# Two-layer transformer forward pass with latent attention, dilated attention and routed experts

A Trainium2 kernel in Tile, and a series of changes to it. Each change is traced through the code, then its result is given.

The residual `h` for 256 tokens stays in SBUF through an MLA layer with a dense FFN and a dilated-attention layer with eight routed experts. `Stream.load` brings weights by sync-queue DMA into slots listed in `S.free`, `split` turns each piece into float32r high and low halves, and `mm3` adds three TensorE products in one of eight one-slot PSUM bank tags. Projections call `S.take()` in the order in which the tiles were added, and queued `bg` steps fill the gaps between pieces. Each expert serves 128 token slots; `rest_of_experts`, under `tc.If(many > P)`, handles overflow with plain float32 loops. Tile dependencies and slot releases order the engines, and `final_half` prepares the last norm of `h` in tiles kept in `fin`, for the closing loop to scale and output.

## The inputs

The reference program's inputs, by name, type and shape:

~~~text
x: float32 [1, 256, 1024]
positions: int32 [1, 256]
norm_attn: float32 [2, 1024]
norm_ffn: float32 [2, 1024]
mla_w_down: float32 [1, 1024, 672]
mla_q_norm: float32 [1, 384]
mla_w_uq: float32 [1, 384, 1536]
mla_kv_norm: float32 [1, 256]
mla_w_ukv: float32 [1, 256, 2048]
mla_w_o: float32 [1, 1024, 1024]
dsw_kv_norm: float32 [1024]
dsw_w_kv: float32 [1024, 6144]
dsw_w_q: float32 [1, 1024, 3072]
dsw_w_o: float32 [1, 1024, 1024]
ffn_w_gate: float32 [1, 1024, 2816]
ffn_w_up: float32 [1, 1024, 2816]
ffn_w_down: float32 [1, 2816, 1024]
moe_router: float32 [1, 1024, 8]
moe_w_gate: float32 [1, 8, 1024, 3584]
moe_w_up: float32 [1, 8, 1024, 3584]
moe_w_down: float32 [1, 8, 3584, 1024]
final_norm: float32 [1024]
~~~

## The kernel

This version passes the check below. Parts that the changes do not touch are left out, as marked.

~~~python
import math
from collections import deque
from contextlib import ExitStack
import numpy as np
import concourse.bass as bass
import concourse.bacc as bacc
import concourse.tile as tile
from concourse import mybir
F32 = mybir.dt.float32
F32R = mybir.dt.float32r
BF16 = mybir.dt.bfloat16
I32 = mybir.dt.int32
AF = mybir.ActivationFunctionType
OP = mybir.AluOpType
AX = mybir.AxisListType
PSUM = bass.MemoryType.PSUM
P = 128
T = 256
NT = T // P
D = 1024
KD = D // P
EPS = 1e-6
THETA = 500000.0
NEG = -1e30
MLA_H, NOPE, ROPE, VD = 16, 64, 32, 64
QL, KVL = 384, 256
BR = ((128, 1), (512, 4), (2048, 16))
NBR, DH, HD, ROT = 3, 16, 64, 16
DK = T + P
FFN = 2816
FCH = [512] * 5 + [256]
FK = FFN // P
NE, ED = 8, 3584
EC = ED // 512
C_ID = 0
C_IOTA = 128
C_TIE = C_IOTA + 128
C_FREQ = C_TIE + 64
C_ROW = C_FREQ + 2
C_N = C_ROW + 1
HALVES = (slice(0, 512), slice(512, 1024))
def _constants():
# ... lines 43 to 48 left out
    for tt in range(NT):
        q = tok[tt * P:(tt + 1) * P]
        key = np.concatenate([np.tile(tok, (P, 1)), np.tile(q.reshape(2, 64).repeat(64, 0), (1, 2))], 1)
# ... lines 52 to 60 left out
    c[:, C_TIE:C_TIE + 64] = np.where(e[None] < e[:, None], 0.0, np.finfo(np.float32).tiny).reshape(1, 64)
    for j, (half, groups) in enumerate(((ROPE // 2, (0, ROPE // 2)), (ROT // 2, (0,)))):
        f = np.power(np.float32(THETA), -np.arange(half, dtype=np.float32) * np.float32(1.0 / half))
        for s in range(0, P, 64):
            for g in groups:
                c[s + g:s + g + half, C_FREQ + j] = -f
                c[s + 32 + g:s + 32 + g + half, C_FREQ + j] = f
    return c, m
RS, PS = 2048, 1024
RAW, RAW_MORE, HL = 5, 6, 5
WARM = 16
FTAIL = 4
class Stream:
    def __init__(self, nc):
        self.nc = nc
        self.tiles, self.pieces = [], []
        self.free = deque()
        self.raw, self.left = {}, {}
        self.n_dma = self.n_split = self.n_taken = 0
        self.ready = deque()
        self.halves = None
    def add(self, src, ks, n):
        i = len(self.tiles)
        self.tiles.append((src, sum(ks) * n))
        at = 0
        for k in ks:
            self.pieces.append((i, at, k, n))
            at += k * n
        self.left[i] = len(ks)
    def add_raw(self, pool, n, tag="raw"):
        self.free.extend([(pool, tag)] * n)
        self.load()
    def load(self):
        while self.n_dma < len(self.tiles) and self.free:
            src, n = self.tiles[self.n_dma]
            pool = self.free.popleft()
            t = pool[0].tile([P, RS], F32, name="raw", tag=pool[1])
            self.nc.sync.dma_start(t[:, :n], src)
            self.raw[self.n_dma] = (t, pool)
            self.n_dma += 1
    def split(self):
        if self.n_split >= len(self.pieces):
            return False
        i, at, k, n = self.pieces[self.n_split]
        if i not in self.raw:
            return False
        t, pool = self.raw[i]
        s = k * n
        wh = self.halves.tile([P, PS], F32R, name="wh")
        wl = self.halves.tile([P, PS], F32R, name="wl")
# ... lines 111 to 115 left out
        if not self.left[i]:
            del self.raw[i]
            self.free.append(pool)
            self.load()
        return True
    def take(self):
        self.n_taken += 1
        while self.n_split < self.n_taken + HL - 2 and self.split():
            pass
        _, _, k, n = self.pieces[self.n_taken - 1]
        wh, wl = self.ready.popleft()
        return wh[:, :k * n].rearrange("p (k n) -> p k n", k=k), wl[:, :k * n].rearrange("p (k n) -> p k n", k=k), k
def rest_of_experts(nc, tc, a, h, x, over, psum, sb, ident):
    V, A, PE = nc.vector, nc.scalar, nc.tensor
    xT = sb.tile([P, KD, T], F32, name="xT")
    for tt in range(NT):
        for j in range(2):
            b = psum.tile([P, 512], F32, name="b4", tag="b4")
            for k in range(4):
                PE.transpose(b[:, k * P:(k + 1) * P], x[:, tt, (4 * j + k) * P:(4 * j + k + 1) * P], ident)
            V.tensor_copy(xT[:, 4 * j:4 * j + 4, tt * P:(tt + 1) * P], b.rearrange("p (k t) -> p k t", k=4))
    for e in range(NE):
        with tc.For_i(0, EC) as c:
            w = {}
            for nm in ("moe_gate", "moe_up", "moe_down"):
                w[nm] = sb.tile([P, 2, RS], F32, name=nm)
                nc.sync.dma_start(w[nm], a[nm][e, bass.ds(c, 1)].rearrange("c t p n -> p (c t) n"))
                w[nm] = w[nm].rearrange("p t n -> p (t n)")
            for tt in range(NT):
                ps = []
                for i, nm in enumerate(("moe_gate", "moe_up")):
                    b = psum.tile([P, 512], F32, name=f"b{i}", tag=f"b{i}")
                    for k in range(KD):
                        PE.matmul(b, xT[:, k, tt * P:(tt + 1) * P], w[nm][:, k * 512:(k + 1) * 512], start=k == 0, stop=k == KD - 1)
                    ps.append(b)
                sg = sb.tile([P, 512], F32, name="sg")
                A.activation(sg, ps[0], AF.Silu)
                V.tensor_mul(sg, ps[1], sg)
                b = psum.tile([P, 512], F32, name="b2", tag="b2")
                for k in range(4):
                    PE.transpose(b[:, k * P:(k + 1) * P], sg[:, k * P:(k + 1) * P], ident)
                hT = sb.tile([P, 512], F32, name="hT")
                A.copy(hT, b)
                for n in range(2):
                    b = psum.tile([P, 512], F32, name="b3", tag="b3")
                    for k in range(4):
                        PE.matmul(b, hT[:, k * P:(k + 1) * P], w["moe_down"][:, (4 * n + k) * 512:(4 * n + k + 1) * 512],
                                  start=k == 0, stop=k == 3)
                    y = h[:, tt, n * 512:(n + 1) * 512]
                    V.scalar_tensor_tensor(y, b, over[:, tt, e:e + 1], y, op0=OP.mult, op1=OP.add)
def build(nc, tc, ctx, a, out):
    def pool(stack, name, bufs=1, space=None):
        kw = {} if space is None else {"space": space}
        return stack.enter_context(tc.tile_pool(name=name, bufs=bufs, reuse_waits="tile", **kw))
    const = pool(ctx, "const")
    psum = pool(ctx, "psum", 1, PSUM)
    state = pool(ctx, "state")
    gains = pool(ctx, "gains")
    tiny = pool(ctx, "tiny", 3)
    V, A, G, PE = nc.vector, nc.scalar, nc.gpsimd, nc.tensor
    S = Stream(nc)
    def add_tiles(w, n):
        per, m = w.shape[2] // n, PS // n
        for t in range(w.shape[0]):
            S.add(w[t], [min(m, per - i) for i in range(0, per, m)], n)
# ... lines 181 to 190 left out
    for n in FCH:
        for w in ("ffn_gate", "ffn_up"):
            add_tiles(a[w][t:t + KD * n // RS], n)
        t += KD * n // RS
    add_tiles(a["ffn_down"], D)
    for g in range(8):
# ... lines 197 to 200 left out
    for i, (e, c) in enumerate(order):
        add_tiles(a["moe_gate"][e, c], 512)
        add_tiles(a["moe_up"][e, c], 512)
        if i:
            add_tiles(a["moe_down"][order[i - 1]], 512)
    w = a["moe_down"][order[-1]]
    add_tiles(w[:1], 512)
    for i in range(2):
        S.add(w[1, :, i * D:(i + 1) * D], [2], 512)
    raw = pool(ctx, "raw", RAW)
    S.halves = pool(ctx, "halves", HL)
    late = pool(ctx, "raw_late", 2)
    xt_pool = pool(ctx, "xt", 1)
    mla = ExitStack()
    mw = pool(mla, "mla_work")
    h = state.tile([P, NT, D], F32, name="h")
    xs = a["x"].rearrange("(t p) d -> p t d", p=P)
    cst = const.tile([P, C_N], F32, name="cst")
    def gain(name, pl=None, tag=None):
        src = a["gain_" + name]
        t = gains.tile([P, D], F32, name="gain") if pl is None else pl.tile([P, src.shape[0]], F32, name=tag or "gain_" + name)
        n = src.shape[0]
        nc.sync.dma_start(t[:, :n], bass.AP(tensor=src.tensor, offset=src.offset, ap=[[0, P], [1, n]]))
        return t
    nc.sync.dma_start(h[:, 0], xs[:, 0])
    nc.sync.dma_start(cst[:, :P], a["cst"][:, :P])
    gT = mw.tile([P, KD], F32, name="gT")
    nc.sync.dma_start(gT, a["gains_T"][:, :KD])
    gT2 = const.tile([P, 2, KD], F32, name="gT2")
    S.add_raw(raw, 2)
    nc.sync.dma_start(h[:, 1], xs[:, 1])
    nc.sync.dma_start(cst[:, P:], a["cst"][:, P:])
    S.add_raw(raw, 1)
    def positions(j, work):
        t = work.tile([P, T], I32, name="pos")
        src = a["positions"]
        nc.sync.dma_start(t, bass.AP(tensor=src.tensor, offset=src.offset + j * T, ap=[[0, P], [1, T]]))
        return t
    pos = positions(0, mw)
    nc.sync.dma_start(gT2.rearrange("p g k -> p (g k)"), a["gains_T"][:, KD:])
    S.add_raw(raw, RAW - 3)
    rt = const.tile([P, KD, 2 * NE], F32R, name="rt")
    ident = cst[:, C_ID:C_ID + P]
    iota = cst[:, C_IOTA:C_IOTA + P]
    half = const.tile([P, 2], F32, name="half")
    V.memset(half, -0.5)
    def bank(i, w=512):
        return psum.tile([P, 512], F32, name=f"b{i}", tag=f"b{i}")
    def mm3(o, xh, xl, wh, wl, start, stop):
        PE.matmul(o, xl, wh, start=start, stop=False)
        PE.matmul(o, xh, wh, start=False, stop=False)
        PE.matmul(o, xh, wl, start=False, stop=stop)
    def split_to(hi, lo, src):
        return A.copy(hi, src), V.tensor_sub(lo, src, hi.bitcast(F32))
    def rms(src, n, junk, eps):
        ssq = tiny.tile([P, 1], F32, name="ssq")
        A.activation(junk, src, AF.Square, accum_out=ssq)
        ms = tiny.tile([P, 1], F32, name="ms")
        V.tensor_scalar(ms, ssq, 1.0 / n, eps, op0=OP.mult, op1=OP.add)
        r = tiny.tile([P, 1], F32, name="r")
        G.tensor_tensor(r, ms, half[:, :1], op=OP.pow)
        return r
    def scaled(o, src, r, g):
        V.scalar_tensor_tensor(o, src, r, g, op0=OP.mult, op1=OP.mult)
    def to_halves(x, hi, lo, tt, classes=1):
        n = P // classes
        if classes == 1:
            hi, lo = (t[:, :, tt * n:(tt + 1) * n] for t in (hi, lo))
        else:
            hi, lo = (t.rearrange("p k (c i) -> p k c i", c=classes)[..., tt * n:(tt + 1) * n] for t in (hi, lo))
            x = x.rearrange("p k (i c) -> p k c i", c=classes)
        return split_to(hi, lo, x)
    def to_T(src, xh, xl, tt, banks):
        for j, b in enumerate(banks):
            for k in range(4):
                PE.transpose(b[:, k * P:(k + 1) * P], src[:, (4 * j + k) * P:(4 * j + k + 1) * P], ident)
            ks = slice(4 * j, 4 * j + 4)
            to_halves(b.rearrange("p (k t) -> p k t", k=4), xh[:, ks], xl[:, ks], tt)
    def mean(ssq):
        ms = tiny.tile([P, 1], F32, name="ms")
        V.scalar_tensor_tensor(ms, ssq[:, :1], EPS, ssq[:, 1:], op0=OP.add, op1=OP.add)
        return ms
    def root(ms):
        r = tiny.tile([P, 1], F32, name="r")
        G.tensor_tensor(r, ms, half[:, :1], op=OP.pow)
        return r
    def square_of_h(tt, n, junk, ssq):
        A.activation(junk, h[:, tt, HALVES[n]], AF.Square, scale=1.0 / 32, accum_out=ssq[:, n:n + 1])
    def mean_of_h(tt, junks):
        ssq = tiny.tile([P, 2], F32, name="ssq2")
        for n, junk in enumerate(junks):
            square_of_h(tt, n, junk, ssq)
        return mean(ssq)
    def rms_of_h(tt, junk):
        return root(mean_of_h(tt, [junk[:, cols] for cols in HALVES]))
    def norm_T(g, dst, banks):
        with tc.high_priority():
            xn = xt_pool.tile([P, NT, D], F32, name="xn", tag="o")
            for tt in range(NT):
                r = rms_of_h(tt, xn[:, tt])
                for cols in HALVES:
                    scaled(xn[:, tt, cols], h[:, tt, cols], r, g[:, cols])
                to_T(xn[:, tt], *dst, tt, [bank(b) for b in banks[tt]])
    def gained_T(gains, banks, classes=1):
        x = xt_pool.tile([P, NT, KD, P], F32, name="xn", tag="o")
        parts = []
        with tc.high_priority():
            for tt in range(NT):
                for j, b in enumerate(banks[tt]):
                    b = bank(b)
                    for k in range(4):
                        PE.transpose(b[:, k * P:(k + 1) * P], h[:, tt, (4 * j + k) * P:(4 * j + k + 1) * P], ident)
                    parts.append((tt, slice(4 * j, 4 * j + 4), b.rearrange("p (k t) -> p k t", k=4)))
        after = ()
        for g, dst in gains:
            with ExitStack() as order:
                if after:
                    for i in after:
                        order.enter_context(tc.issue_after(i.ins))
                else:
                    order.enter_context(tc.high_priority())
                for tt, ks, b in parts:
                    V.tensor_mul(x[:, tt, ks], b, g[:, ks, None].to_broadcast([P, 4, P]))
                    after = to_halves(x[:, tt, ks], *(d[:, ks] for d in dst), tt, classes)
    def xt(name):
        return tuple(xt_pool.tile([P, KD, T], F32R, name=f"{name}{s}", tag=f"xa{s}") for s in "hl")
    def natural(x, k, tt):
        return x[:, k, tt * P:(tt + 1) * P]
    def of_halves(x, k, tt):
        return natural(x[k // 4], k % 4, tt)
    def proj(outs, xh, xl, kk, n, step=None, of=natural):
        c = 0
        while c < kk:
            wh, wl, k = S.take()
            for tt in range(NT):
                for i in range(k):
                    mm3(outs[tt][:, :n], of(xh, c + i, tt), of(xl, c + i, tt), wh[:, i], wl[:, i], c + i == 0, c + i == kk - 1)
            c += k
            if step:
                step()
    def proj_T(banks, xh, xl, kk, n, step=None, taken=()):
        c, m = 0, n // P
        taken = deque(taken)
        while c < kk:
            wh, wl, k = taken.popleft() if taken else S.take()
            for j in range(m):
                o = banks[j // 2][:, j % 2 * T:j % 2 * T + T]
# ... lines 348 to 357 left out
    def out_proj(oh, ol, kk, banks, tail, step):
        ws = []
        for c in range(kk):
            step(c)
            wh, wl, _ = S.take()
            ws.append((c, wh, wl))
            if c < kk - tail:
                out_mm(oh, ol, kk, banks, ws, range(NT))
                ws = []
        for tt in range(NT):
            for n in range(2):
                out_mm(oh, ol, kk, banks, ws, [tt], [n])
                with tc.high_priority():
                    V.tensor_add(h[:, tt, n * 512:(n + 1) * 512], banks[tt][n], h[:, tt, n * 512:(n + 1) * 512])
    def out_mm(oh, ol, kk, banks, ws, tts, ns=range(2)):
        for c, wh, wl in ws:
            for tt in tts:
                for n in ns:
                    mm3(banks[tt][n], oh[:, c, tt * P:(tt + 1) * P], ol[:, c, tt * P:(tt + 1) * P],
                        wh[:, 0, n * 512:(n + 1) * 512], wl[:, 0, n * 512:(n + 1) * 512], c == 0, c == kk - 1)
    bg = deque()
    def run(n=1):
        while bg and n > 0:
            bg.popleft()()
            n -= 1
    def swapped(o, src):
        for r in range(0, P, 32):
            A.copy(o[r:r + 32], src[r ^ 32:(r ^ 32) + 32])
    zero = mw.tile([P, 512], BF16, name="zero")
    V.memset(zero, 0.0)
    b = bank(7)
    for _ in range(WARM):
        PE.matmul(b, zero[:, :P], zero, start=True, stop=True)
    x0 = xt("x0")
    gained_T([(gT, x0)], ((4, 5), (6, 7)))
    junk = mw.tile([P, 512], F32, name="junk")
    r0, eps0 = [], []
    for tt in range(NT):
        ms = mean_of_h(tt, [junk, junk])
        eps0.append(mw.tile([P, 1], F32, name=f"eps{tt}"))
        V.tensor_scalar(eps0[tt], ms, EPS, None, op0=OP.mult)
        r0.append(root(ms))
    g_lora = gain("lora", mw)
    causal = mw.tile([P, T], F32, name="causal")
    nc.sync.dma_start(causal, a["masks"][:, :T])
    def angles(j, pos, co, si, work):
        ang = work.tile([P, T], F32, name="ang")
        ki = work.tile([P, T], I32, name="ki")
        kf = work.tile([P, T], F32, name="kf")
# ... lines 407 to 418 left out
    acos = mw.tile([P, T], F32, name="acos")
    asin = mw.tile([P, T], F32, name="asin")
    krp = mw.tile([P, NT, P], F32, name="krp")
    G.memset(krp, 0.0)
    kT2 = [mw.tile([P, 4, T], F32, name=f"kT{i}") for i in range(2)]
    cT = late.tile([P, RS], F32R, name="raw").rearrange("p (k t) -> p k t", k=KD)
    cqT = cT[:, :3], cT[:, 3:6]
    cT = late.tile([P, RS], F32R, name="raw").rearrange("p (k t) -> p k t", k=KD)
    ckvT = cT[:, :2], cT[:, 2:4]
    bq = [bank(0), bank(1)]
    proj(bq, *x0, KD, QL)
    angles(0, pos, acos, asin, mw)
    bkv = [bank(2), bank(3)]
    def lora(src, n, g, dst, b, tt):
        cn = mw.tile([P, QL], F32, name="cn", bufs=2)
        with tc.high_priority():
            r = rms(src, n, cn[:, :n], eps0[tt])
            scaled(cn[:, :n], src, r, g)
        return lambda: lora_T(cn, n, dst, b, tt)
    def lora_T(cn, n, dst, b, tt):
        k = n // P
        with tc.high_priority():
            for i in range(k):
                PE.transpose(b[:, i * P:(i + 1) * P], cn[:, i * P:(i + 1) * P], ident)
            split_to(dst[0][:, :, tt * P:(tt + 1) * P], dst[1][:, :, tt * P:(tt + 1) * P],
                     b[:, :n].rearrange("p (k t) -> p k t", k=k))
# ... lines 445 to 456 left out
    def mla_turned(dsts, src):
        t = mw.tile([P, T], F32, name="turn", bufs=2)
        u = mw.tile([P, T], F32, name="turnu", bufs=2)
        swapped(u, src)
        V.tensor_mul(t, src, acos)
        V.tensor_mul(u, u, asin)
        for rows, dst in zip((slice(0, 64), slice(64, P)), dsts):
            V.tensor_add(dst, *(x[rows, None].to_broadcast([64, dst.shape[1], T]) for x in (t, u)))
    def keys_turned():
        b = bank(5)
        for tt in range(NT):
            PE.transpose(b[:, tt * P:(tt + 1) * P], krp[:, tt], ident)
        mla_turned([kT2[0][64:, j::2] for j in range(2)], b[:, :T])
        G.tensor_copy(kT2[1][64:], kT2[0][64:])
    bg.append(keys_turned)
    pj = [0]
    def next_bank():
        pj[0] = (pj[0] + 1) % 4
        return bank((0, 1, 2, 4)[pj[0]])
    oTh, oTl = (mw.tile([P, KD, T], F32R, name=f"oT{s}") for s in "hl")
    mla_scale = 1.0 / math.sqrt(NOPE + ROPE)
    qTs, kTs, vs = {}, {}, {}
    def softmax(pt, src, mask, scale, neg, sm):
        V.tensor_tensor_reduce(pt, src, mask, scale=-scale, scalar=1e30, op0=OP.add, op1=OP.min, accum_out=neg)
        A.activation(pt, pt, AF.Exp, bias=neg, scale=-1.0, accum_out=sm)
    def mla_pair(hg, pr):
        c = {}
        def scores():
# ... lines 485 to 491 left out
            neg = mw.tile([P, 4], F32, name="neg", bufs=4)
            sm = mw.tile([P, 4], F32, name="sm", bufs=4)
            pt = mw.tile([P, 2, 384], F32, name="pt", bufs=2)
            for s in range(2):
                for qt in range(NT):
                    n = (qt + 1) * P
                    m = causal[:, P:] if qt == 0 else causal
                    i = 2 * s + qt
                    softmax(pt[:, s, qt * P:qt * P + n], b[s][:, qt * P:qt * P + n], m, mla_scale,
                            neg[:, i:i + 1], sm[:, i:i + 1])
            c["pt"], c["sm"] = pt, sm
        def norm():
            rc = mw.tile([P, 4], F32, name="rc", bufs=4)
            V.reciprocal(rc, c["sm"])
            for s in range(2):
                for qt in range(NT):
                    n = (qt + 1) * P
                    i = 2 * s + qt
                    x = c["pt"][:, s, qt * P:qt * P + n]
                    V.tensor_scalar(x, x, rc[:, i:i + 1], None, op0=OP.mult)
        def trans(s):
            def go():
                b = bank(5)
                pt = c["pt"]
                for i, at in enumerate((0, 1, 2)):
                    PE.transpose(b[:, i * P:(i + 1) * P], pt[:, s, at * P:(at + 1) * P], ident)
                pT = mw.tile([P, 384], F32, name="pT", bufs=3)
                (A.copy if s else V.tensor_copy)(pT, b[:, :384])
                c[s] = pT
            return go
        def av():
            b = bank(3)
            for kt in range(NT):
                for s in range(2):
                    v = vs[hg][:, kt, 2 * pr + s]
                    if kt == 0:
                        PE.matmul(b[64 * s:64 * s + 64, :T], v, c[s][:, :T], start=True, stop=False)
                    else:
                        PE.matmul(b[64 * s:64 * s + 64, P:T], v, c[s][:, T:], start=False, stop=True)
            split_to(oTh[:, 2 * hg + pr], oTl[:, 2 * hg + pr], b[:, :T])
        return [scores, norm, trans(0), trans(1), av]
    def interleave(x, y, lag):
        o = []
        for i in range(max(len(x), len(y) + lag)):
            if i < len(x):
                o.append(x[i])
            if 0 <= i - lag < len(y):
                o.append(y[i - lag])
        return o
    for hg in range(4):
        qb = [next_bank(), next_bank()]
        proj_T(qb, *cqT, 3, 384)
        qTs[hg] = mw.tile([P, 4, T], F32, name="qT", bufs=2)
# ... lines 545 to 556 left out
        vs[hg] = mw.tile([P, NT, 4, VD], F32, name="v", bufs=2)
# ... lines 558 to 564 left out
    last = 5
    out_proj(oTh, oTl, KD, [[bank(0), bank(1)], [bank(2), bank(4)]], KD - last, lambda c: run(99 if c >= last else 2))
    mla.close()
    ffn = ExitStack()
    fw = pool(ffn, "ffn_work")
    g_ffn0 = gain("ffn0")
    x1 = xt("x1")
    norm_T(g_ffn0, x1, ((3, 5), (6, 7)))
    fT = tuple(fw.tile([P, FK, T], F32R, name=f"fT{s}") for s in "hl")
    turns = gains.tile([P, D], F32, name="gain")
# ... lines 575 to 577 left out
    for n in FCH:
        for i in range(2):
            b = [bank(2 * i), bank(2 * i + 1)][:n // 256 if f0 else 2]
            if f0:
                proj_T(b, *x1, KD, n, run)
            else:
                proj(b, *x1, KD, n, run)
            if not i:
                sg = []
                for j, t in enumerate(b):
                    sg.append(fw.tile([P, 512], F32, name=f"sg{j}"))
                    A.activation(sg[j], t, AF.Silu)
        hb = []
        for j, t in enumerate(b):
            hb.append(fw.tile([P, 512], F32, name=f"hb{j}", bufs=2))
            V.tensor_mul(hb[j], t, sg[j])
            if f0:
                k = slice(f0 + 2 * j, f0 + 2 * j + 2)
                split_to(fT[0][:, k], fT[1][:, k], hb[j].rearrange("p (k t) -> p k t", k=2))
        if not f0:
            bg.extend(lambda tt=tt, hb=hb: to_T(hb[tt], fT[0], fT[1], tt, [bank(4 + tt)]) for tt in range(NT))
            bg.append(lambda: angles(1, pos, dcos, dsin, fw))
        f0 += n // P
    out_proj(*fT, FK, [[bank(6), bank(7)], [bank(0), bank(1)]], FTAIL, lambda c: run())
    ffn.close()
    dsw = ExitStack()
    dx = pool(dsw, "dsw_x")
    xq = tuple(late.tile([P, RS], F32R, name="raw").rearrange("p (k t) -> p k t", k=KD) for _ in "hl")
    masks = dx.tile([P, NT * DK], F32, name="masks")
    nc.sync.dma_start(masks, a["masks"][:, T:])
    router = dx.tile([P, KD, NE], F32, name="router")
    nc.sync.dma_start(router.rearrange("p k e -> p (k e)"), a["router"])
    xkv = xt("xkv")
    gained_T([(gT2[:, 0], xkv), (gT2[:, 1], xq)], ((4, 5), (2, 3)), 4)
    rcol = dx.tile([P, NT], F32, name="rcol")
    rs = []
    for tt in range(NT):
        rs.append(dx.tile([P, P], F32, name=f"rs{tt}"))
        r = root(mean_of_h(tt, [bank(6), bank(7)]))
        V.tensor_copy(rs[tt], r.to_broadcast([P, P]))
    def factors():
        b = bank(3)
        for tt in range(NT):
            PE.matmul(b[:, :T].rearrange("p (c i) -> p c i", c=4)[..., tt * 32:tt * 32 + 32], rs[tt],
                      ident.rearrange("p (i c) -> p c i", c=4), start=True, stop=True)
        row = dx.tile([P, T], F32, name="row")
        V.tensor_copy(row, b[:, :T])
        for t in (dcos, dsin):
            V.tensor_mul(t, t, row)
        for tt in range(NT):
            PE.transpose(b[:, T + tt * P:T + (tt + 1) * P], row[:, tt * P:(tt + 1) * P], ident)
        V.tensor_copy(rcol, b[:, T:].rearrange("p (t n) -> p t n", t=NT)[:, :, 0])
    bg.append(factors)
    bg.append(lambda: split_to(rt[:, :, :NE], rt[:, :, NE:], router))
    dw = pool(dsw, "dsw_attn")
    oT = xt_pool.tile([P, KD, T], F32, name="oT1", tag="o")
    dsw_scale = 1.0 / math.sqrt(HD)
    rot = [0, 3]
    def rb():
        rot[0] ^= 1
        return bank(3 + rot[0])
    def next4():
        rot[1] = (rot[1] + 1) % 4
        return bank((0, 1, 2, 5)[rot[1]])
    def turned(nm, b0, b1):
        t = dw.tile([P, NBR, T], F32, name=f"d{nm}T", bufs=2)
        u = dw.tile([P, NBR, T], F32, name="dsw", bufs=2)
        parts = ((slice(0, 2), b0.rearrange("p (j t) -> p j t", j=2)), (slice(2, 3), b1[:, None, :T]))
        for js, b in parts:
            swapped(u[:, js], b)
            V.tensor_mul(t[:, js], b, dcos[:, None].to_broadcast([P, b.shape[1], T]))
        V.tensor_mul(u, u, dsin[:, None].to_broadcast([P, NBR, T]))
        V.tensor_add(t, t, u)
        hi, lo = (dw.tile([P, T], F32R, name=f"d{nm}T{x}", bufs=2) for x in "hl")
        split_to(hi, lo, t[:, 0])
        return t, hi, lo
    def dsw_pair(g):
        c = {"pt": {}, "pT": {}}
        qT, kT, v = qTs[g], kTs[g], vs[g]
        def scores(qt):
            def go():
                b = [bank(3), bank(4)] if g == 7 and qt else [bank(6), bank(7)]
                q = slice(qt * P, (qt + 1) * P)
                for n, (i, j) in enumerate(((2, 1), (1, 1), (1, 2))):
# ... lines 662 to 671 left out
                neg = dw.tile([P, 2], F32, name="neg", bufs=4)
                sm = dw.tile([P, 2], F32, name="sm", bufs=4)
                for s in range(2):
                    pt = dw.tile([P, DK], F32, name="dpt", bufs=6)
                    softmax(pt, b[s][:, :DK], masks[:, qt * DK:(qt + 1) * DK], dsw_scale, neg[:, s:s + 1], sm[:, s:s + 1])
                    c["pt"][qt, s] = pt
                rc = dw.tile([P, 2], F32, name="rc", bufs=4)
# ... lines 679 to 683 left out
        def trans(qt, s):
            def go():
                if s not in c["pT"]:
                    c["pT"][s] = dw.tile([P, 3, NT, P], F32, name="dpT", bufs=3)
                b = rb()
                for i in range(3):
                    PE.transpose(b[:, i * P:(i + 1) * P], c["pt"][qt, s][:, i * P:(i + 1) * P], ident)
                (A.copy if s else V.tensor_copy)(c["pT"][s][:, :, qt], b[:, :DK].rearrange("p (k q) -> p k q", k=3))
            return go
        def av():
            b = rb()
            rows = [slice(64 * s, 64 * s + 64) for s in range(2)]
            pT = c["pT"]
            for kt in range(NT):
                for s in range(2):
                    PE.matmul(b[rows[s], :T], v[:, kt, 0, s], pT[s][:, kt].rearrange("p a q -> p (a q)"), start=kt == 0, stop=False)
            for k in range(4):
                for s in range(2):
                    PE.matmul(b[rows[s], 64 * k:64 * k + 64], v[:, k // 2, 1 + k % 2, s], pT[s][:, 2, k // 2, rows[k % 2]],
                              start=False, stop=k == 3)
            A.copy(oT[:, g].rearrange("p (i c) -> p c i", c=4), b[:, :T].rearrange("p (c i) -> p c i", c=4))
        return [scores(0), scores(1), trans(0, 0), trans(0, 1), trans(1, 0), trans(1, 1), av]
    qTs, kTs, vs = {}, {}, {}
    for g in range(8):
        for nm, x, dsts in (("k", xkv, kTs), ("q", xq, qTs)):
            b = [next4(), next4()]
            proj_T(b, *x, KD, 384, run)
            dsts[g] = turned(nm, *b)
        b = [next4(), next4()]
        proj(b, *xkv, KD, 384, run)
        vs[g] = dw.tile([P, NT, 3, 2, HD], F32, name="dv", bufs=2)
# ... lines 715 to 721 left out
        bg.extend(dsw_pair(g))
    S.add_raw(late, 2)
    oTh, oTl = xt("oT")
    def step(c):
        if c >= last:
            run(99)
        split_to(oTh[:, c], oTl[:, c], oT[:, c])
        run(2)
    out_proj(oTh, oTl, KD, [[bank(0), bank(1)], [bank(2), bank(5)]], KD - last, step)
    dsw.close()
    moe = ExitStack()
    g_ffn1 = gain("ffn1")
    ms = pool(moe, "moe_state")
    work = ExitStack()
    S.add_raw(pool(work, "raw_more", RAW_MORE), RAW_MORE)
    mo = pool(work, "moe_work")
    for x in "hl":
        S.add_raw(xt_pool, 1, f"xa{x}")
    comb = ms.tile([P, NT, NE], F32, name="comb")
    over = ms.tile([P, NT, NE], F32, name="over")
    posx = ms.tile([P, NT, NE], F32, name="posx")
    most = ms.tile([P, 1], I32, name="most")
    early = mo.tile([P, 2 * P], F32, name="oh")
    trib, oneb = (early[:, i * 64:(i + 1) * 64].bitcast(BF16) for i in range(2))
    V.tensor_scalar(trib, iota, cst[:, C_ROW:C_ROW + 1], None, op0=OP.is_gt)
    V.memset(oneb, 1.0)
    rw = pool(work, "route")
    tie = cst[:, C_TIE:C_TIE + 64].rearrange("p (e j) -> p e j", e=NE)
    xnT = tuple([mo.tile([P, 4, T], F32R, name=f"xg{s}", bufs=2) for _ in range(2)] for s in "hl")
    xr = xt_pool.tile([P, NT, D], F32, name="xr", tag="o")
    lg = rw.tile([P, NT, NE], F32, name="lg")
    sel = rw.tile([P, NT, NE], F32, name="sel")
    selb = rw.tile([P, NT, NE], BF16, name="selb")
    urgent = tc.high_priority()
    urgent.__enter__()
    for tt in range(NT):
        r = rms_of_h(tt, xr[:, tt])
        for cols in HALVES:
            scaled(xr[:, tt, cols], h[:, tt, cols], r, g_ffn1[:, cols])
    for tt in range(NT):
        for j in range(2):
            to_T(xr[:, tt, j * 512:(j + 1) * 512], xnT[0][j], xnT[1][j], tt, [bank(((3, 4), (6, 7))[tt][j])])
        b = bank((5, 3)[tt])
        for k in range(KD):
# ... lines 766 to 769 left out
        rank = rw.tile([P, NE], F32, name="rank")
# ... lines 771 to 785 left out
    mf = rw.tile([P, 1], F32, name="mf")
# ... lines 787 to 789 left out
    def weights_of_experts():
        m1 = rw.tile([P, NT], F32, name="m1")
        V.tensor_reduce(m1, lg, axis=AX.X, op=OP.max)
        ex = rw.tile([P, NT, NE], F32, name="ex")
# ... lines 794 to 796 left out
        den = rw.tile([P, NT], F32, name="den")
        V.tensor_reduce(den, ex, axis=AX.X, op=OP.add)
        V.reciprocal(den, den)
        V.tensor_mul(comb, ex, den[:, :, None].to_broadcast([P, NT, NE]))
        V.tensor_scalar(over, posx, P - 0.5, None, op0=OP.is_gt)
        V.tensor_mul(over, over, comb)
    xg, ohT = {}, {}
    def slots(e):
        oh = mo.tile([P, NT * P], F32R, name="oh").rearrange("p (t s) -> p t s", t=NT)
        for tt in range(NT):
            V.tensor_scalar(oh[:, tt], iota, posx[:, tt, e:e + 1], None, op0=OP.is_equal)
        return oh
    def slots_T(e, oh):
        b = bank(4)
        for tt in range(NT):
            PE.transpose(b[:, tt * P:(tt + 1) * P], oh[:, tt].bitcast(F32), ident)
        ohT[e] = mo.tile([P, T], F32R, name="ohT", bufs=2)
        A.copy(ohT[e], b[:, :T])
    def gather(e, oh):
        xg[e] = [mo.tile([P, KD, P], F32R, name=f"xg{s}", bufs=2) for s in "hl"]
        for j in range(2):
            b = bank(4 + j)
            for i in range(4):
                for tt in range(NT):
                    PE.matmul(b[:, i * P:(i + 1) * P], xr[:, tt, (4 * j + i) * P:(4 * j + i + 1) * P], oh[:, tt].bitcast(F32),
                              start=tt == 0, stop=tt == NT - 1)
            split_to(xg[e][0][:, 4 * j:4 * j + 4], xg[e][1][:, 4 * j:4 * j + 4], b.rearrange("p (k s) -> p k s", k=4))
    def scatter(e, n, src, last):
        if last:
            ye = mo.tile([P, 2, 512], F32R, name="xgh", bufs=2)
        else:
            ye = gains.tile([P, 2, 512], F32R, name="gain")
# ... lines 829 to 838 left out
    def hidden_T(e, c):
        if (e, c) == order[-1]:
            return tuple(mo.tile([P, KD, P], F32R, name=f"xg{s}", bufs=2)[:, :4] for s in "hl")
        if c and c % 2 == 0:
            t = gains.tile([P, 2, 4, P], F32R, name="gain")
            return t[:, 0], t[:, 1]
        return tuple(mo.tile([P, 4, P], F32R, name=f"hT{s}") for s in "hl")
    def half_proj(b, x):
        c = 0
        while c < KD:
            wh, wl, k = S.take()
            for i in range(k):
                mm3(b, x[0][:, c], x[1][:, c], wh[:, i], wl[:, i], c == 0, c == KD - 1)
                c += 1
    fin = {}
    def final_half(n):
        if not fin:
            mine = [x for x in S.free if x[0] in (raw, late)]
            for nm in ("gain", "o", "junk"):
                pl, tag = mine.pop(0)
                fin[nm] = pl.tile([P, RS], F32, name="raw", tag=tag).rearrange("p (t d) -> p t d", t=NT)
            src = a["gain_final"]
            nc.sync.dma_start(fin["gain"][:, 0], bass.AP(tensor=src.tensor, offset=src.offset, ap=[[0, P], [1, D]]))
            fin["ssq"] = ms.tile([P, NT, 2], F32, name="fin_ssq")
        for tt in range(NT):
            square_of_h(tt, n, fin["junk"][:, tt, HALVES[n]], fin["ssq"][:, tt])
            (V if n else G).tensor_mul(fin["o"][:, tt, HALVES[n]], h[:, tt, HALVES[n]], fin["gain"][:, 0, HALVES[n]])
    def down(e, c, hT, bb, then=int):
        for n in range(2):
            if n:
                then()
            for kt in range(0, 4, 2):
                wh, wl, _ = S.take()
                for i in range(2):
                    mm3(bb[n], hT[0][:, kt + i], hT[1][:, kt + i], wh[:, i], wl[:, i], c + kt + i == 0, c == EC - 1 and kt + i == 3)
            if c == EC - 1:
                bg.append(lambda n=n: scatter(e, n, bb[n], e == NE - 1 and n))
                if e == NE - 1:
                    run(99)
    gb = [bank(0), bank(1)]
    proj(gb, *xnT, KD, 512, of=of_halves)
    gh = [mo.tile([P, NT, 512], F32R, name=f"xg{s}", bufs=2) for s in "hl"]
# ... lines 881 to 891 left out
    for e in range(NE):
        for c in range(EC):
# ... lines 894 to 896 left out
            sg = mo.tile([P, 512], F32, name="msg", bufs=1)
# ... lines 898 to 904 left out
            def turn():
                b = bank(3)
                for i in range(4):
                    PE.transpose(b[:, i * P:(i + 1) * P], sg[:, i * P:(i + 1) * P], ident)
                split_to(hT[0], hT[1], b.rearrange("p (k t) -> p k t", k=4))
            hT = hidden_T(e, c)
            if prev:
                if prev[1] == 0:
                    bbs[prev[0]] = [bank(6), bank(7)]
                down(*prev, bbs[prev[0]], turn)
            else:
                turn()
            prev = (e, c, hT)
            if c == 3 and e + 1 < NE:
                oh = slots(e + 1)
                gather(e + 1, oh)
                slots_T(e + 1, oh)
    down(*prev, bbs[prev[0]])
    work.close()
    many = nc.values_load(most[0:1, 0:1], min_val=0, max_val=T)
    with tc.If(many > P):
        rest = ExitStack()
        rest_of_experts(nc, tc, a, h, xr, over, psum, pool(rest, "rest"), ident)
        rest.close()
        final_half(0)
    final_half(1)
    moe.close()
    od = out.rearrange("(t p) d -> p t d", p=P)
    for tt in range(NT):
        r = root(mean(fin["ssq"][:, tt]))
        x, y = (fin["o"][:, tt, cols] for cols in HALVES)
        A.activation(x, x, AF.Copy, scale=r)
        A.dma_start(od[:, tt, HALVES[0]], x)
        V.tensor_scalar(y, y, r, None, op0=OP.mult)
        nc.sync.dma_start(od[:, tt, HALVES[1]], y)
def _rows(w, n, per):
    kk, nn = w.shape
    return w.reshape(kk // P // per, per, P, nn // n, n).transpose(3, 0, 2, 1, 4).reshape(nn // n, kk // P // per, P, per * n)
def _inputs(x, positions, norm_attn, norm_ffn, mla_w_down, mla_q_norm, mla_w_uq, mla_kv_norm, mla_w_ukv, mla_w_o,
# ... lines 944 to 964 left out
    n["dsw_wo"] = _rows(dsw_w_o[0], D, 2)[0]
    for nm, w in (("ffn_gate", ffn_w_gate[0]), ("ffn_up", ffn_w_up[0])):
        cuts = np.cumsum([0] + FCH)
        n[nm] = np.concatenate([_rows(w[:, lo:hi], hi - lo, RS // (hi - lo))[0] for lo, hi in zip(cuts, cuts[1:])])
    n["ffn_down"] = _rows(ffn_w_down[0], D, 2)[0]
    turned = np.concatenate([np.arange(ROT // 2), np.arange(ROT, 40), np.arange(ROT // 2, ROT), np.arange(40, HD)])
    def heads(w, cols=slice(None)):
        w = w.reshape(D, NBR, 8, 2, HD)[..., cols].transpose(0, 2, 1, 3, 4).reshape(D, NBR * DH * HD)
        return _rows(w, 384, 4)
    kv = dsw_w_kv.reshape(D, 2, NBR * DH * HD)
    n["dsw_k"], n["dsw_v"], n["dsw_q"] = heads(kv[:, 0], turned), heads(kv[:, 1]), heads(dsw_w_q[0], turned)
    for nm, w in (("moe_gate", moe_w_gate), ("moe_up", moe_w_up)):
        n[nm] = np.stack([_rows(w[0, e], 512, 4) for e in range(NE)])
    n["moe_down"] = moe_w_down[0].reshape(NE, EC, 4, P, 2, 512).transpose(0, 1, 4, 3, 2, 5).reshape(NE, EC, 2, P, RS)
    return n
def kernel(**inputs):
    from concourse.bass_utils import run_bass_kernel_spmd
    arrays = {k: np.ascontiguousarray(v) for k, v in _inputs(**{k: np.asarray(v) for k, v in inputs.items()}).items()}
    nc = bacc.Bacc("TRN2", target_bir_lowering=False, num_devices=1)
    aps = {k: nc.dram_tensor(k, v.shape, mybir.dt.from_np(v.dtype), kind="ExternalInput").ap() for k, v in arrays.items()}
    out = nc.dram_tensor("out", (T, D), F32, kind="ExternalOutput").ap()
    with tile.TileContext(nc) as tc, ExitStack() as ctx:
        build(nc, tc, ctx, aps, out)
    r = run_bass_kernel_spmd(nc, [arrays], core_ids=[0])
    return r.results[0]["out"].reshape(1, T, D)
~~~

## The check

Each version is built for the chip and then run in the instruction-level simulator with its race detector on. The run must end, and the outputs must be finite and agree with the reference within bounds. A version can fail by a data race (a PSUM bank conflict among them), a semaphore race, a deadlock, NaN or inf, wrong values, a read of memory that it has not written, or a refusal by the build. The simulator fills memory that was never written with NaN and refuses most reads of bytes that still belong to an earlier tile. Tile gives a tile its slot at its first write; tiles of one tag take their slots in the order in which the code first writes them, while other ready work may be reordered; a deadlock over slots is found when the kernel is built.

## Change 1, to the kernel above

This one passes the check and is taken as given; some later changes start from it.

~~~diff
--- before.py
+++ after.py
@@ -67,7 +67,7 @@
                 c[s + 32 + g:s + 32 + g + half, C_FREQ + j] = f
     return c, m
 RS, PS = 2048, 1024
-RAW, RAW_MORE, HL = 5, 6, 5
+RAW, RAW_MORE, HL = 6, (1, 4), 5
 WARM = 16
 FTAIL = 4
 class Stream:
@@ -125,7 +125,7 @@
         _, _, k, n = self.pieces[self.n_taken - 1]
         wh, wl = self.ready.popleft()
         return wh[:, :k * n].rearrange("p (k n) -> p k n", k=k), wl[:, :k * n].rearrange("p (k n) -> p k n", k=k), k
-def rest_of_experts(nc, tc, a, h, x, over, psum, sb, ident):
+def rest_of_experts(nc, tc, a, h, x, over, psum, sb, raw, ident):
     V, A, PE = nc.vector, nc.scalar, nc.tensor
     xT = sb.tile([P, KD, T], F32, name="xT")
     for tt in range(NT):
@@ -138,15 +138,18 @@
         with tc.For_i(0, EC) as c:
             w = {}
             for nm in ("moe_gate", "moe_up", "moe_down"):
-                w[nm] = sb.tile([P, 2, RS], F32, name=nm)
-                nc.sync.dma_start(w[nm], a[nm][e, bass.ds(c, 1)].rearrange("c t p n -> p (c t) n"))
-                w[nm] = w[nm].rearrange("p t n -> p (t n)")
+                src = a[nm][e, bass.ds(c, 1)].rearrange("c t p n -> p (c t) n")
+                w[nm] = [raw.tile([P, RS], F32, name="raw") if nm == "moe_gate" else sb.tile([P, RS], F32, name=f"{nm}{i}")
+                         for i in range(2)]
+                for t in range(2):
+                    nc.sync.dma_start(w[nm][t], src[:, t])
             for tt in range(NT):
                 ps = []
                 for i, nm in enumerate(("moe_gate", "moe_up")):
                     b = psum.tile([P, 512], F32, name=f"b{i}", tag=f"b{i}")
                     for k in range(KD):
-                        PE.matmul(b, xT[:, k, tt * P:(tt + 1) * P], w[nm][:, k * 512:(k + 1) * 512], start=k == 0, stop=k == KD - 1)
+                        PE.matmul(b, xT[:, k, tt * P:(tt + 1) * P], w[nm][k // 4][:, k % 4 * 512:k % 4 * 512 + 512],
+                                  start=k == 0, stop=k == KD - 1)
                     ps.append(b)
                 sg = sb.tile([P, 512], F32, name="sg")
                 A.activation(sg, ps[0], AF.Silu)
@@ -159,7 +162,7 @@
                 for n in range(2):
                     b = psum.tile([P, 512], F32, name="b3", tag="b3")
                     for k in range(4):
-                        PE.matmul(b, hT[:, k * P:(k + 1) * P], w["moe_down"][:, (4 * n + k) * 512:(4 * n + k + 1) * 512],
+                        PE.matmul(b, hT[:, k * P:(k + 1) * P], w["moe_down"][n][:, k * 512:(k + 1) * 512],
                                   start=k == 0, stop=k == 3)
                     y = h[:, tt, n * 512:(n + 1) * 512]
                     V.scalar_tensor_tensor(y, b, over[:, tt, e:e + 1], y, op0=OP.mult, op1=OP.add)
@@ -390,10 +393,9 @@
         PE.matmul(b, zero[:, :P], zero, start=True, stop=True)
     x0 = xt("x0")
     gained_T([(gT, x0)], ((4, 5), (6, 7)))
-    junk = mw.tile([P, 512], F32, name="junk")
     r0, eps0 = [], []
     for tt in range(NT):
-        ms = mean_of_h(tt, [junk, junk])
+        ms = mean_of_h(tt, [bank(2), bank(3)])
         eps0.append(mw.tile([P, 1], F32, name=f"eps{tt}"))
         V.tensor_scalar(eps0[tt], ms, EPS, None, op0=OP.mult)
         r0.append(root(ms))
@@ -600,6 +602,7 @@
         f0 += n // P
     out_proj(*fT, FK, [[bank(6), bank(7)], [bank(0), bank(1)]], FTAIL, lambda c: run())
     ffn.close()
+    S.add_raw(pool(ctx, "raw_dsw", RAW_MORE[0]), RAW_MORE[0])
     dsw = ExitStack()
     dx = pool(dsw, "dsw_x")
     xq = tuple(late.tile([P, RS], F32R, name="raw").rearrange("p (k t) -> p k t", k=KD) for _ in "hl")
@@ -733,7 +736,7 @@
     g_ffn1 = gain("ffn1")
     ms = pool(moe, "moe_state")
     work = ExitStack()
-    S.add_raw(pool(work, "raw_more", RAW_MORE), RAW_MORE)
+    S.add_raw(pool(work, "raw_more", RAW_MORE[1]), RAW_MORE[1])
     mo = pool(work, "moe_work")
     for x in "hl":
         S.add_raw(xt_pool, 1, f"xa{x}")
@@ -853,7 +856,7 @@
     fin = {}
     def final_half(n):
         if not fin:
-            mine = [x for x in S.free if x[0] in (raw, late)]
+            mine = [x for x in S.free if x[0] is raw]
             for nm in ("gain", "o", "junk"):
                 pl, tag = mine.pop(0)
                 fin[nm] = pl.tile([P, RS], F32, name="raw", tag=tag).rearrange("p (t d) -> p t d", t=NT)
@@ -924,7 +927,7 @@
     many = nc.values_load(most[0:1, 0:1], min_val=0, max_val=T)
     with tc.If(many > P):
         rest = ExitStack()
-        rest_of_experts(nc, tc, a, h, xr, over, psum, pool(rest, "rest"), ident)
+        rest_of_experts(nc, tc, a, h, xr, over, psum, pool(rest, "rest"), late, ident)
         rest.close()
         final_half(0)
     final_half(1)
~~~

## Change 2, on top of change 1

~~~diff
--- before.py
+++ after.py
@@ -139,8 +139,7 @@
             w = {}
             for nm in ("moe_gate", "moe_up", "moe_down"):
                 src = a[nm][e, bass.ds(c, 1)].rearrange("c t p n -> p (c t) n")
-                w[nm] = [raw.tile([P, RS], F32, name="raw") if nm == "moe_gate" else sb.tile([P, RS], F32, name=f"{nm}{i}")
-                         for i in range(2)]
+                w[nm] = [raw.tile([P, RS], F32, name="raw") for _ in range(2)]
                 for t in range(2):
                     nc.sync.dma_start(w[nm][t], src[:, t])
             for tt in range(NT):
@@ -856,7 +855,7 @@
     fin = {}
     def final_half(n):
         if not fin:
-            mine = [x for x in S.free if x[0] is raw]
+            mine = [x for x in S.free if x[0] in (raw, late)]
             for nm in ("gain", "o", "junk"):
                 pl, tag = mine.pop(0)
                 fin[nm] = pl.tile([P, RS], F32, name="raw", tag=tag).rearrange("p (t d) -> p t d", t=NT)
~~~

The change takes all six weight tiles of a `rest_of_experts` pass from the two-slot `late` pool and lets `final_half` pick its three tiles from `raw` or `late`. Two things are to be checked: whether the tiles in `fin` leave `late` the slots that `rest_of_experts` needs, and whether each weight tile's last reader can run before the tile that needs its slot is first written.

`S.free` is first in, first out, and `take` splits three pieces ahead. At `S.add_raw(late, 2)` the seven older slots (six `raw`, one `raw_dsw`) hold three `dsw_wo` tiles and expert tiles 0-3, so `late` gets tiles 4 and 5. `out_proj` hands four older slots to 6-9, `raw_more` gets 10-13, `xt_pool` 14 and 15; then tile i + 15 reuses tile i's slot. The 56 chunks make 56·4 + 55·2 + 3 = 337 tiles, so the final queue lists the slots of 322-336: those of 7-15, then 1-6. Six older slots precede `late`, at most one of them `raw_dsw`. `fin` takes only `raw`, and both `late` slots come free.

The gate matmuls of `tt` 1 need bank `b0`, which the `AF.Silu` activation of `tt` 0 releases, so every gate read can precede the up loads. `V.tensor_mul(sg, ps[1], sg)` releases `b1`, so both up groups finish without a down tile. Then two `moe_down` tiles serve both `tt`. Two slots suffice.

Verdict: it passes the check.

Result: the version passed the check.

## Change 3, to the kernel above

~~~diff
--- before.py
+++ after.py
@@ -390,10 +390,9 @@
         PE.matmul(b, zero[:, :P], zero, start=True, stop=True)
     x0 = xt("x0")
     gained_T([(gT, x0)], ((4, 5), (6, 7)))
-    junk = mw.tile([P, 512], F32, name="junk")
     r0, eps0 = [], []
     for tt in range(NT):
-        ms = mean_of_h(tt, [junk, junk])
+        ms = mean_of_h(tt, [bank(2), bank(3)])
         eps0.append(mw.tile([P, 1], F32, name=f"eps{tt}"))
         V.tensor_scalar(eps0[tt], ms, EPS, None, op0=OP.mult)
         r0.append(root(ms))
~~~

The change drops the SBUF tile `junk` and sends the discarded squares of the first `mean_of_h` calls to PSUM tiles from `bank(2)` and `bank(3)`. Two things are to be checked: whether the tiles of tags `b2` and `b3` are released before `bkv` is first written in those banks, and whether the sums in `ssq2` stay the same with the squares written to PSUM.

Each `mean_of_h(tt, [bank(2), bank(3)])` makes one tile of tag `b2` and one of `b3`, in a PSUM pool with one slot per tag. The only access to each is the `A.activation(junk, ...)` of `square_of_h`, which reads `h` and waits for no later work. Until then `WARM` uses bank 7 and `gained_T` banks 4 to 7, so nothing else holds these two. Tag order is `tt` 0, `tt` 1, then `bkv = [bank(2), bank(3)]`. Each square tile is released by its one ScalarE write, so `bkv` finds its slots free.

The output is `[P, 512]` float32, exactly one 2 KiB bank, a 4-byte write that ScalarE may make to PSUM. The Trainium skill, in "ScalarE activation tables: per-element evaluation and per-set limits", says the accumulator output adds the fp32 results along the free dimension into the engine's accumulator, and that the instruction takes SBUF or PSUM operands. `accum_out=ssq[:, n:n + 1]` still lands in SBUF, one column per half, so `mean` adds the same two sums.

Verdict: it passes the check.

Result: the version passed the check.

## Change 4, on top of change 1

~~~diff
--- before.py
+++ after.py
@@ -856,7 +856,7 @@
     fin = {}
     def final_half(n):
         if not fin:
-            mine = [x for x in S.free if x[0] is raw]
+            mine = [x for x in S.free if x[0] in (raw, late)]
             for nm in ("gain", "o", "junk"):
                 pl, tag = mine.pop(0)
                 fin[nm] = pl.tile([P, RS], F32, name="raw", tag=tag).rearrange("p (t d) -> p t d", t=NT)
@@ -927,7 +927,7 @@
     many = nc.values_load(most[0:1, 0:1], min_val=0, max_val=T)
     with tc.If(many > P):
         rest = ExitStack()
-        rest_of_experts(nc, tc, a, h, xr, over, psum, pool(rest, "rest"), late, ident)
+        rest_of_experts(nc, tc, a, h, xr, over, psum, pool(rest, "rest"), raw, ident)
         rest.close()
         final_half(0)
     final_half(1)
~~~

The change lets `final_half` pick its three tiles from `raw` or `late` and has `rest_of_experts` take its two `moe_gate` tiles from `raw` instead of `late`. Two things are to be checked: whether `raw` has two slots that neither `fin` nor an unreleased stream tile holds when `moe_gate` is loaded, and whether any `late` entry that `final_half` pops stands for a slot that can be released.

`raw` has `RAW` = 6 slots. `final_half` makes three tiles from `S.free`, so `fin` holds at most three of them, up to the closing output DMAs. Stream tiles in `raw` are read only by `split`, and `take` keeps that three pieces ahead; with two of the last `down`'s four pieces taken, every piece is split, before the branch. `rest_of_experts` writes two `raw` tiles per pass, both for `moe_gate`; the other four weights come from `sb`. Three plus two is five of six, so the loop has its slots with `fin` alive, and the gate matmuls of `tt` 1 end each pass's use.

An entry returns to the queue at `self.free.append(pool)`, under `if not self.left[i]`, when all pieces of its tile are split. `load` removes an entry whenever it places a newer tile, so one still listed has no newer tenant. A popped `late` entry thus names a slot whose reads all stand earlier in the code, and it can be released. `rest_of_experts` no longer writes `late`, so a `fin` tile there would block nothing.

Verdict: it passes the check.

Result: the version passed the check.

## Change 5, on top of change 2

~~~diff
--- before.py
+++ after.py
@@ -926,7 +926,7 @@
     many = nc.values_load(most[0:1, 0:1], min_val=0, max_val=T)
     with tc.If(many > P):
         rest = ExitStack()
-        rest_of_experts(nc, tc, a, h, xr, over, psum, pool(rest, "rest"), late, ident)
+        rest_of_experts(nc, tc, a, h, xr, over, psum, pool(rest, "rest"), raw, ident)
         rest.close()
         final_half(0)
     final_half(1)
~~~

The change has `rest_of_experts` take all six weight tiles of a pass from the six-slot `raw` pool instead of the two-slot `late` pool. Two things are to be checked: whether the `raw` slots left beside the tiles in `fin` let every weight tile get a slot in first-write order, and whether matmuls for both `tt` can release earlier weight tiles before later ones are loaded.

The closing loop reads `fin["ssq"][:, tt]` and `HALVES[0]` of `fin["o"]` whether or not the branch runs, so half 0 is also made ahead of it and `fin` is live across it. Its tiles come from the head of a first-in, first-out queue. `late` joined with expert tiles 4 and 5; 15 slots recycle through 337 tiles, so the queue starts at the slots of tiles 7, 8 and 9, and those of 1, 2 and 3 also precede `late`; at most one of these six is `raw_dsw`, which the filter skips. `fin` holds three of six `raw` slots.

The body of `with tc.For_i(0, EC) as c:` writes six tiles of tag `raw`. Their `dma_start` lines wait for no matmul, and the loop is scheduled as a discrete unit over a six-slot pool, so each tile takes its own slot. The matmuls of both `tt` release slots only inside the body, too late to let it begin.

The loop needs six slots and three are free. Of the other three, `fin["o"]` waits for the output DMAs, which need `final_half(1)`; the gain and junk tiles wait for `final_half(1)` itself, and that waits for the `h` the loop updates. The circle is closed: deadlock.

Verdict: it deadlocks.

Result: the version deadlocked.

~~~text
DeadlockException: Deadlock detected!
Tile raw_15265 (needed by I-15253, BassTileLoopBlock from kernel.py::138) is waiting for a slot of tag 'raw' (without tag= or offset=, a tile's tag is its name) of pool 'raw' (bufs=6); only 3 of that tag's slots are held (by raw_15190, raw_15191, raw_15192), but this control-flow block can't start until as many are free as its body uses.
If the tiles on a line above must be live at the same time, raise bufs= for their tag or give some of them another tag.
  line 988, in kernel: with tile.TileContext(nc) as tc, ExitStack() as ctx:
~~~
